# A change to a kernel

A Trainium2 kernel in raw Bass. Each change is traced through the code before it is run; then its result is given, and at the end why.

## The inputs

From the reference program:

~~~python
D_MODEL = 1024
BATCH = 1
SEQ = 2048
DEPTH = 1
DEC_BATCH = 1
DEC_SEQ = 32
PAST_LEN = 1024
CHUNK = 64
MIX_WIDTH = D_MODEL
D_POOL = MIX_WIDTH // 2
POOL_WINDOWS = (2, 4, 8, 16)
POOL_GROUPS = len(POOL_WINDOWS)
POOL_GC = D_POOL // POOL_GROUPS
POOL_HIST = max(POOL_WINDOWS) - 1
D_ATTN = MIX_WIDTH - D_POOL
HEAD_DIM = 64
N_HEADS = D_ATTN // HEAD_DIM
N_KV_HEADS = 2
KV_GROUP = N_HEADS // N_KV_HEADS
N_IDX_HEADS = 8
D_IDX = 32
TOPK_MAX = 256
Q_BLOCK = 128
NUM_BUCKETS = 32
MAX_DISTANCE = 1024
EPS = 1e-6
ATTN_SCALE = HEAD_DIM ** -0.5
INDEX_SCALE = (D_IDX ** -0.5) * (N_IDX_HEADS ** -0.5)
_IN_SIZES = (D_POOL, D_POOL, N_HEADS * HEAD_DIM, N_KV_HEADS * HEAD_DIM, N_KV_HEADS * HEAD_DIM,
             N_IDX_HEADS * D_IDX, D_IDX, N_IDX_HEADS, D_ATTN)
IN_COLS = sum(_IN_SIZES)
_SPLITS = tuple(int(s) for s in np.cumsum(_IN_SIZES)[:-1])
kernel_name = "hybrid_pool_dsa_streaming_step"
_drawn_inputs = setup_inputs
def setup_inputs(seed: int = 0) -> dict:
    key = jax.random.key(seed)
    ks = jax.random.split(key, 16)
    f32 = jnp.float32
    return {
        "x_prompt": jax.random.normal(ks[0], (BATCH, SEQ, D_MODEL), f32),
        "x_sample": jax.random.normal(ks[1], (DEC_BATCH, DEC_SEQ, D_MODEL), f32),
        "cache_k": jax.random.normal(ks[2], (DEPTH, DEC_BATCH, PAST_LEN, N_KV_HEADS, HEAD_DIM), f32),
        "cache_v": jax.random.normal(ks[3], (DEPTH, DEC_BATCH, PAST_LEN, N_KV_HEADS, HEAD_DIM), f32),
        "cache_kidx": jax.random.normal(ks[4], (DEPTH, DEC_BATCH, PAST_LEN, D_IDX), f32),
        "state_pool": jax.random.normal(ks[5], (DEPTH, DEC_BATCH, POOL_HIST, D_POOL), f32),
        "rel_bias": 0.5 * jax.random.normal(ks[6], (NUM_BUCKETS, N_HEADS), f32),
        "g_pre": 1.0 + 0.01 * jax.random.normal(ks[7], (DEPTH, D_MODEL), f32),
        "w_in": jax.random.normal(ks[8], (DEPTH, D_MODEL, IN_COLS), f32) * D_MODEL ** -0.5,
        "w_pool": jax.random.normal(ks[9], (DEPTH, POOL_GROUPS, POOL_GC, POOL_GC), f32) * POOL_GC ** -0.5,
        "pool_scale": 1.0 + 0.01 * jax.random.normal(ks[10], (DEPTH, D_POOL), f32),
        "w_out": jax.random.normal(ks[11], (DEPTH, MIX_WIDTH, D_MODEL), f32) * MIX_WIDTH ** -0.5,
        "g_post": 1.0 + 0.01 * jax.random.normal(ks[12], (DEPTH, D_MODEL), f32),
    }
def setup_inputs(seed=0):
    import zlib
    import numpy as np
    out = dict(_drawn_inputs(seed))
    spreads = {}
    factors = {}
    for name, (base, spread) in spreads.items():
        noise = np.random.default_rng([zlib.crc32(name.encode()), seed]).standard_normal(out[name].shape)
        drawn = base * np.exp(spread * noise) if base else spread * noise
        out[name] = __import__('jax').numpy.asarray(drawn.astype(out[name].dtype))
    for name, factor in factors.items():
        out[name] = (out[name] * factor).astype(out[name].dtype)
    return out
~~~

## The kernel

This version passes the check below. Parts that the changes do not touch are left out, as marked.

~~~python
from contextlib import ExitStack
import numpy as np
import concourse.bass as bass
from concourse import mybir
ALU = mybir.AluOpType
ACT = mybir.ActivationFunctionType
AX = mybir.AxisListType
F32 = mybir.dt.float32
F32R = mybir.dt.float32r
BF16 = mybir.dt.bfloat16
F16 = mybir.dt.float16
I32 = mybir.dt.int32
U32 = mybir.dt.uint32
P = 128
D = 1024
DC = D // P
SEQ, DEC, PAST = 2048, 32, 1024
CHUNK = 64
NPT = SEQ // P
ST = NPT
NT = NPT + 1
TOKENS = NT * P
DPOOL, NG = 512, 4
HIST = 15
UOFF = 16
NH, HD, NKV, GRP = 8, 64, 2, 4
NIH, DI = 8, 32
TOPK = 256
NBUCKETS = 32
# ... lines 30 to 34 left out
BIAS_TILES = 6
BIAS_W = BIAS_TILES * P
GLEN = BIAS_W + P - 1
# ... lines 38 to 45 left out
EARLY = range(TOPK // P, 6)
# ... lines 47 to 55 left out
def phase1_steps():
    steps = [("N", 0), ("N", 1), ("N", 2)]
# ... lines 58 to 73 left out
    def pool_part():
        while windows:
            b, g = windows.pop(0)
            steps.append(("PD", b, g))
            steps.append(("PL", b, g))
    for b, (t0, nt) in enumerate(BLOCKS):
# ... lines 80 to 85 stand in the diff
        ahead = [BLOCKS[b + 1][0] + i for i in range(min(3, BLOCKS[b + 1][1]))] if b + 1 < len(BLOCKS) else []
        if nt == 1:
# ... lines 88 to 128 left out
def number(steps):
    fa, fg, fd, fi = {}, {}, {}, {}
    for s in steps:
# ... lines 132 to 138 left out
        elif k in ("Q", "U"):
            fa[s] = len(fa)
        elif k in ("GB", "GA"):
            fg[s] = len(fg)
# ... lines 143 to 149 stand in the diff
    return fa, fg, fd, fi
def build(nc, A):
    ctx = ExitStack()
    with ctx:
        keep = {}
        def sb(stack, name, shape, dt):
            return stack.enter_context(nc.sbuf_tensor(name, shape, dt))
        def sem(name):
            return ctx.enter_context(nc.semaphore(name))
        def dram(name, shape, dt=F32):
            return nc.dram_tensor(name, shape, dt, kind="Internal").ap()
        q_dram = dram("q_scratch", (P, GRP, TOKENS))
        gb_dram = dram("gb_scratch", (P, GRP, TOKENS))
        ma_dram = dram("ma_scratch", (P, NG, TOKENS))
        s_dram = dram("s_scratch", (NT, P, SEQ))
        m_dram = dram("mask_scratch", (EARLY[-1] + 1, P, SEQ), BF16)
        g_dram = dram("bias_scratch", (NH, P, GLEN))
        k_dram = dram("sample_keys_scratch", (NKV, P, PAST + P))
# ... lines 168 to 179 stand in the diff
    n += 1
    dve.wait_ge(done, n)
    dve.tensor_scalar(y.bitcast(I32), ms.bitcast(I32), -0.5, MAGIC, ALU.mult, ALU.add).then_inc(done, 1)
    n += 1
    for _ in range(3):
        dve.wait_ge(done, n)
        dve.tensor_tensor(tmp, y, ms, ALU.mult).then_inc(done, 1)
# ... lines 187 to 197 left out
        self.above = sb(st, f"above{tiles}", [P, keys], BF16)
        self.reach = sb(st, f"reach{tiles}", [P, keys], BF16)
# ... lines 200 to 204 left out
    for s, unit in zip(scores, units):
# ... lines 206 to 234 left out
def choose(dve, done, n, B, i, s):
# ... lines 236 to 250 left out
    link(dve.tensor_tensor_scan(s, B.reach[:, 0:w], B.above[:, 0:w], 0.0, ALU.add, ALU.subtract))
    link(dve.tensor_tensor(B.above[:, 0:w], B.reach[:, 0:w], B.above[:, 0:w], ALU.add))
    dve.wait_ge(done, n)
    link(dve.scalar_tensor_tensor(B.reach[:, 0:w], s, B.room[:, col], B.above[:, 0:w],
# ... lines 255 to 261 stand in the diff
    norm_order = {s[1]: i for i, s in enumerate(x for x in steps if x[0] == "N")}
    pool_order = {s[1:]: i for i, s in enumerate(x for x in steps if x[0] == "PL")}
    with ExitStack() as st:
# ... lines 265 to 274 left out
        kq = sb(st, "kq", [P, 2, 552], F32)
        qs = sb(st, "qs", [P, NIH, 3 * DI], F32)
        ks = sb(st, "ks", [P, 3 * DI], F32)
        wi = sb(st, "wi", [P, 2, NIH], F32)
        qiT = sb(st, "qiT", [3 * DI, 2, NIH, P], F32R)
        kiT = sb(st, "kiT", [3 * DI, SEQ], F32R)
        relu = sb(st, "relu", [P, 2, 1024], F32)
        S = sb(st, "S", [P, 2, SEQ], F32)
# ... lines 283 to 285 left out
        U = sb(st, "U", [P, NG, UOFF + 512], F32)
        win = sb(st, "win", [P, 2, UOFF + 512], F32)
# ... lines 288 to 293 stand in the diff
        gpre_in = sem("gpre_in")
# ... lines 295 to 300 left out
        dve_chain = sem("dve_chain")
# ... lines 302 to 304 left out
        fd_full, fd_free = sem("fd_full"), sem("fd_free")
        fi_full, fi_free = sem("fi_full"), sem("fi_free")
        relu_used = sem("relu_used")
        split_done = sem("split_done")
# ... lines 309 to 314 left out
        d_ready = sem("d_ready")
# ... lines 316 to 322 stand in the diff
        g_slot = {s: i for i, s in enumerate(g_stores)}
        q_slot = {s: i for i, s in enumerate(x for x in steps if x[0] == "Q")}
        tm_order = {s[1]: i for i, s in enumerate(x for x in steps if x[0] == "TM")}
        n_kc = PAST // P
# ... lines 327 to 334 left out
        with nc.Block() as block:
            @block.sync
            def _(sp):
                def load_x(i, t):
                    if i >= 3:
                        prev = [u for u in norm_order if norm_order[u] == i - 3][0]
                        sp.wait_ge(fa_full, fa["H", prev, 1] + 1)
                    if t == ST:
                        sp.wait_ge(x_zeroed, 1)
                        sp.dma_start(xs[0:DEC, i % 3, :], A["x_sample"][0]).then_inc(x_in[i % 3], 16)
                    else:
                        sp.dma_start(xs[:, i % 3, :], A["x_prompt"][0, t * P:(t + 1) * P, :]).then_inc(x_in[i % 3], 16)
                order = sorted(norm_order, key=norm_order.get)
# ... lines 348 to 353 stand in the diff
                for c in range(DC):
                    sp.dma_start(W[:, c, 0:C_K], w_rows[c, :, 0:C_K]).then_inc(wb_in[c], 16)
                sp.dma_start(pscale[:], A["pool_scale"]).then_inc(small_in, 16)
# ... lines 357 to 368 stand in the diff
                    elif s[0] == "TM":
# ... lines 370 to 374 left out
                        kk = A[f"new_k_{new}"][0, 0, a:b].rearrange("t k d -> t (k d)")
# ... lines 376 to 424 left out
                    elif s[0] == "SM":
# ... lines 426 to 428 left out
                        sp.dma_start(m_dram[t, :, 0:n], B.reach[:, 0:n]).then_inc(m_out, 16)
                sp.wait_ge(m_out, 16 * len(EARLY))
                for i in range(2):
                    sp.wait_ge(kq_out[i], 48 * len(range(i, NT, 2)))
# ... lines 433 to 439 stand in the diff
                pool.memset(identb[:], 0.0).then_inc(ident_done, 1)
                pool.memset(onesb[:], 1.0).then_inc(ident_done, 1)
# ... lines 442 to 447 left out
                for s in steps:
                    if s == ("H", ST - 3):
                        i = norm_order[ST]
                        prev = [u for u in norm_order if norm_order[u] == i - 3][0]
                        pool.wait_ge(fa_full, fa["H", prev, 1] + 1)
                        pool.memset(xs[:, i % 3, :], 0.0).then_inc(x_zeroed, 1)
                    elif s[0] == "PL":
                        b, g = s[1:]
                        w = 2 << g
                        T = width(b)
# ... lines 458 to 466 left out
                        while step < w:
# ... lines 468 to 474 left out
                            src = dst
                            step *= 2
                            level += 1
                        if b == 0:
                            pool.wait_ge(win_chain, chain)
                            pool.tensor_tensor(src[:, UOFF:UOFF + HIST], src[:, UOFF:UOFF + HIST],
                                               fix[:, g, 0:HIST], ALU.mult).then_inc(win_chain, 1)
                            chain += 1
                        if b < len(BLOCKS) - 2:
                            pool.wait_ge(d_ready, k + 1)
# ... lines 485 to 491 stand in the diff
                        act.wait_ge(x_in[i % 3], 16 * (i // 3 + 1))
# ... lines 493 to 505 left out
                    elif s[0] == "TM":
                        t = s[1]
                        o = tm_order[t]
                        for part, (a, b) in enumerate(((0, 256), (256, 552))):
                            k = fa["TM", t, part]
# ... lines 511 to 517 stand in the diff
                    elif s[0] == "Q":
# ... lines 519 to 534 left out
                    elif s[0] in ("GB", "GA"):
                        k = fg[s]
                        T = width(s[1])
# ... lines 538 to 543 left out
                        else:
                            m = pool_order[s[1:]]
                            dst = sga[:, m % 2, 0:T]
                            if m >= 2:
                                prev = [u for u in pool_order if pool_order[u] == m - 2][0]
                                act.wait_ge(fd_free, fd["PL", *prev] + 1)
                        act.activation(dst, banks[2][:, 0:T], ACT.Tanh, scale=0.5).then_inc(fg_tanh, 1)
                    elif s[0] == "TR":
                        t = s[1]
# ... lines 553 to 568 stand in the diff
                        act.wait_ge(fi_full, k + 1)
                        if k >= 2:
                            act.wait_ge(relu_used, k - 1)
                        act.activation(relu[:, k % 2, 0:b - a], wide[k % 2][:, 0:b - a], ACT.Relu)\
                           .then_inc(fi_free, 1)
            @block.tensor
            def _(pe):
# ... lines 576 to 580 left out
                def fd_bank(key):
                    k = fd[key]
                    if k >= 1:
                        pe.wait_ge(fd_free, k)
                    return banks[3]
# ... lines 586 to 592 left out
                def score(_, t, h, c):
# ... lines 594 to 597 left out
                    pe.wait_ge(fd_free, fd["TR", t, 2] + 1)
                    for x in range(a, b, 512):
                        y = min(x + 512, b)
# ... lines 601 to 606 stand in the diff
                        t = s[1]
                        i = norm_order[t]
                        pe.wait_ge(h_ready, i + 1)
                        for half in range(2):
                            bank = fa_bank(("H", t, half))
                            for c in range(4):
                                col = (4 * half + c) * P
                                tr = pe.transpose(bank[:, c * P:(c + 1) * P], xs[:, i % 3, col:col + P], identf[:])
                            tr.then_inc(fa_full, 1)
                        last_h = fa["H", t, 1]
                    elif s[0] == "TM":
# ... lines 618 to 623 stand in the diff
                            pieces = inside[s][part * len(inside[s]) // 2:(part + 1) * len(inside[s]) // 2]
                            contract(bank[:, 0:b - a], lambda c: hT[:, c, tt:tt + P], lambda c: W[:, c, a:b], pieces)\
                                .then_inc(fa_full, 1)
                    elif s[0] in ("Q", "GA", "U", "GB"):
                        b, g = s[1:]
                        T = width(b)
                        if s[0] != "GB":
                            pe.wait_ge(w_scaled, 2 * DC)
                        if s[0] in ("GA", "GB"):
# ... lines 633 to 635 left out
                            bank, full = banks[2], fg_full
                        else:
                            bank, full = fa_bank(s), fa_full
                        base = {"Q": C_Q, "GA": C_GA, "U": C_U, "GB": C_GB}[s[0]] + g * P
                        contract(bank[:, 0:T], lambda c: W[:, c, base:base + P], lambda c: hT[:, c, 0:T],
                                 inside[s]).then_inc(full, 1)
                    elif s[0] == "TR":
# ... lines 643 to 651 stand in the diff
                                tr = pe.transpose(bank[0:3 * DI, h * P:(h + 1) * P], qs[:, 4 * half + h, :],
                                                  identf[:])
                            tr.then_inc(fd_full, 1)
                    elif s[0] == "KC":
                        j = s[1]
# ... lines 657 to 662 stand in the diff
                        for g in range(NG):
                            tr = pe.transpose(bank[:, g * 16:g * 16 + HIST], rows[:, g * P:(g + 1) * P],
                                              identf[0:HIST, 0:HIST])
                        tr.then_inc(fd_full, 1)
                    elif s[0] == "NP":
                        b = s[1]
                        bank = fd_bank(s)
                        last = UOFF + (512 if b < len(BLOCKS) - 1 else DEC)
                        for g in range(NG):
                            pe.wait_ge(fa_free, fa["U", b, g] + 1)
                            tr = pe.transpose(bank[0:HIST, g * P:(g + 1) * P], U[:, g, last - HIST:last], identf[:])
                        tr.then_inc(fd_full, 1)
                    elif s[0] == "PL":
                        b, g = s[1:]
                        T = width(b)
# ... lines 678 to 685 left out
            def _(dve):
# ... lines 687 to 689 left out
                def scale_w(sems, a, b):
                    dve.wait_ge(gpre_in, 16)
                    for c in range(DC):
# ... lines 693 to 698 stand in the diff
                        i = norm_order[t]
                        dve.wait_ge(ss_done, i + 1)
                        n = inverse_root(dve, dve_chain, n, small[:, 0:1], small[:, 1:2], small[:, 2:3],
# ... lines 702 to 707 left out
                    elif s[0] == "TM":
# ... lines 709 to 716 left out
                        if o >= 1:
                            dve.wait_ge(fd_full, fd["TR", o - 1, 2] + 1)
                        if t == ST:
# ... lines 720 to 725 stand in the diff
                        dve.tensor_copy(ks[:, 2 * DI:3 * DI].bitcast(F32R), ki).then_inc(split_done, 1)
                        if o >= 2:
# ... lines 728 to 735 stand in the diff
                    elif s[0] == "KC":
                        j = s[1]
                        dve.wait_ge(kc_in, 16)
                        if j == 0:
                            dve.wait_ge(fd_full, fd["TR", NPT - 1, 2] + 1)
                        else:
                            dve.wait_ge(fd_full, fd["KC", j - 1] + 1)
                        dve.tensor_copy(ks[:, 0:DI].bitcast(F32R), kc[:, j, :]).then_inc(kc_split, 1)
                        dve.tensor_copy(ks[:, 2 * DI:3 * DI].bitcast(F32R), kc[:, j, :]).then_inc(kc_split, 1)
# ... lines 745 to 747 left out
                        if j == 0:
                            last = ("I", NPT - 1, NIH - 1, len(score_chunks(NPT - 1)) - 1)
# ... lines 750 to 755 stand in the diff
                        dve.tensor_copy(U[:, :, 1:UOFF], banks[3][:, 0:64].rearrange("p (g r) -> p g r", g=NG)
                                        [:, :, 0:HIST]).then_inc(fd_free, 1)
                    elif s[0] == "NP":
                        dve.wait_ge(fd_full, fd[s] + 1)
                        dve.tensor_copy(rows[:], banks[3][0:HIST, :]).then_inc(fd_free, 1)
                    elif s[0] in ("GB", "GA"):
                        k = fg[s]
                        T = width(s[1])
                        dve.wait_ge(fg_tanh, k + 1)
                        if s[0] == "GB":
                            dst = gst[:, g_slot[s] % 2, 0:T]
# ... lines 767 to 770 left out
                    elif s[0] == "PD":
                        b, g = s[1:]
                        T = width(b)
# ... lines 774 to 777 left out
                    elif s[0] == "PL":
                        b, g = s[1:]
                        T = width(b)
# ... lines 781 to 803 left out
                    elif s[0] == "I":
# ... lines 805 to 818 left out
                        if h == NIH - 1 and c == len(score_chunks(t)) - 1:
# ... lines 820 to 836 left out
                            dve.wait_ge(dve_chain, n)
                            bits = unit[:, t:t + 1].bitcast(I32)
                            dve.tensor_scalar(bits, bits, EXPONENT, None, ALU.bitwise_and).then_inc(dve_chain, 1)
                            n += 1
                            dve.wait_ge(dve_chain, n)
                            dve.tensor_scalar(bits, bits, -1.0, INVERSE, ALU.mult, ALU.add).then_inc(dve_chain, 1)
                            n += 1
# ... lines 844 to 850 stand in the diff
    def group(p):
# ... lines 852 to 863 left out
        for kv in range(NKV):
# ... lines 865 to 868 left out
    def jobs(p):
        return [(t, kv, kt) for t in group(p) for kv in range(NKV) for kt in range(key_tiles(t))]
    def last_fl(t, kv=NKV - 1):
# ... lines 872 to 878 stand in the diff
    FIRST = next(p for p in range(NGR) if searched(p))
    def slot(p, i):
        return p % 2 * 2 + i
# ... lines 882 to 892 stand in the diff
        B = Search(sb, st, 2, SEQ)
        mask = sb(st, "mask", [P, 2, SEQ], BF16)
        act_junk = sb(st, "act_junk", [P, SEQ], BF16)
# ... lines 896 to 911 left out
        mxp = sb(st, "mxp", [P, NH, 4], F32)
# ... lines 913 to 943 stand in the diff
        mask_done = sem("mask_done")
# ... lines 945 to 955 left out
        with nc.Block() as block:
            @block.sync
            def _(sp):
# ... lines 959 to 966 left out
                def load_mask(t):
                    if t in EARLY:
                        sp.wait_ge(fl_full, last_fl(t - 2) + 1)
                        n = key_tiles(t) * P
                        sp.dma_start(mask[:, t % 2, 0:n], m_dram[t, :, 0:n]).then_inc(mask_in[t % 2], 16)
                def load_q(t):
                    if t >= NT:
                        return
                    if t >= 1:
                        sp.wait_ge(q_split, 2 * t)
                    for kv in range(NKV):
# ... lines 978 to 1014 stand in the diff
                    if p == NGR - 1:
                        sp.wait_ge(pv_step, last_fl(ST - 1) + 1)
                        for kv in range(NKV):
                            sp.dma_start(k2[kv][:, 0:NSK * P].bitcast(F32), k_dram[kv]).then_inc(ks_in, 16)
                            sp.dma_start(vx[:, 0:PAST // P, 2 * kv, :],
                                         A["cache_v"][0, 0, :, kv].rearrange("(j p) d -> p j d", p=P))\
                              .then_inc(ks_in, 16)
# ... lines 1022 to 1055 left out
            def _(pool):
                def low(t):
                    pool.wait_ge(q_split, 2 * t + 1)
                    if t >= 2:
# ... lines 1060 to 1067 stand in the diff
                    pool.wait_ge(plain_mask, 2 * t + 1)
                    pool.memset(mask[0:CHUNK, t, n - CHUNK:n], MASKED).then_inc(plain_mask, 1)
# ... lines 1070 to 1102 left out
            def _(act):
# ... lines 1104 to 1108 left out
                def take_sums(t, kv):
# ... lines 1110 to 1112 left out
                    own = slice(kv * HD, (kv + 1) * HD)
                    other = slice((1 - kv) * HD, (2 - kv) * HD)
                    act.activation(osum[own, t % 2], wide[0][own, kv * 512:(kv + 1) * 512], ACT.Copy)\
# ... lines 1116 to 1131 stand in the diff
                    nonlocal done
                    t = group(p)[i]
                    s = S[:, slot(p, i), 0:key_tiles(t) * P]
                    act.wait_ge(S_in[slot(p, i)], 16 * loads(p))
                    act.activation(s, s, ACT.Copy, scale=unit[:, t:t + 1]).then_inc(halved, 1)
# ... lines 1137 to 1168 left out
                for p in range(NGR + 1):
# ... lines 1170 to 1176 left out
                    def advance(k):
                        for _ in range(min(k, len(pieces))):
                            kind, *at = pieces.pop(0)
                            if kind == "S":
                                normalise_tile(ahead, *at)
                            elif kind == "count":
                                count_tile(ahead, *at)
# ... lines 1184 to 1191 stand in the diff
                                act.wait_ge(o_free, 4 * t + 2 * i)
                            act.activation(sq[:], wide[1][:, i * 512:(i + 1) * 512], ACT.Square,
# ... lines 1194 to 1201 left out
                    for at, (t, kv, kt) in enumerate(jobs(p)):
# ... lines 1203 to 1211 left out
                        if kt == key_tiles(t) - 1:
                            waiting.append((t, kv))
                            if kv == NKV - 1 and t + 2 < NT:
                                high(t + 2)
                    for w in waiting:
                        take_sums(*w)
# ... lines 1218 to 1236 stand in the diff
                        if t == ST:
                            pe.wait_ge(ks_in, 96)
# ... lines 1239 to 1309 left out
            def _(dve):
                n = 0
                def link(ins):
# ... lines 1313 to 1331 stand in the diff
                    nonlocal n
# ... lines 1333 to 1441 left out
    onehot = (bucket[None, :] == np.arange(NBUCKETS)[:, None]).astype(np.float32)
# ... lines 1443 to 1461 left out
    A = {n: nc.dram_tensor(n, a.shape, mybir.dt.from_np(a.dtype), kind="ExternalInput").ap() for n, a in arrays.items()}
    for n, shape in OUTPUTS.items():
        A[n] = nc.dram_tensor(n, shape, F32, kind="ExternalOutput").ap()
# ... lines 1465 to 1473 left out
~~~

## The check

Each version is built for the chip and then run in the instruction-level simulator with its race detector on. The run must end, and the outputs must be finite and agree with the reference within bounds. A version can fail by a data race, a semaphore race, a deadlock, NaN or inf, wrong values, a read of memory that it has not written, or a refusal by the build. The simulator fills memory that was never written with NaN and refuses most reads of bytes that still belong to an earlier tile. The race detector takes semaphore waits and drains, with what follows from them, as order. Queue order serves between TensorE's matmuls and transposes, except in the row-tile case below; on another engine it does not order a compute instruction's write after an earlier compute instruction's read, whatever the distance. It also counts as data races, when nothing orders them, two engines on one PSUM bank and 32-partition quadrant, reads included; two matmuls from different row tiles of one tiling mode into one bank and quadrant; and two Pool instructions in which different Q7 cores both read or both write the same 16 partitions, the cores being counted from each operand's start partition. A wait on an engine's compute instruction covers its earlier compute instructions. Most reads of SBUF or PSUM bytes last written under another tensor's name are refused, padding included.

## Change 1, to the kernel above

~~~diff
--- before.py
+++ after.py
@@ -80,6 +80,8 @@
         for i in range(nt):
             steps.append(("H", t0 + i))
             spread(1)
+            if 0 <= t0 + i - 4 < PAST // P:
+                steps.append(("CK", t0 + i - 4))
             seek()
             if i == 0 and nt == 4:
                 steps.append(("N", t0 + 3))
@@ -143,7 +145,7 @@
         elif k == "TR":
             for i in range(3):
                 fd["TR", s[1], i] = len(fd)
-        elif k in ("PL", "KC", "HIST", "NP"):
+        elif k in ("PL", "KC", "CK", "HIST", "NP"):
             fd[s] = len(fd)
         elif k == "I":
             fi[s] = len(fi)
@@ -168,12 +170,13 @@
         identf = sb(ctx, "identf", [P, P], F32)
         identb = sb(ctx, "identb", [P, P], BF16)
         onesb = sb(ctx, "onesb", [P, P], BF16)
-        kT = sb(ctx, "kT", [P, SEQ], F32)
+        k2 = [sb(ctx, f"k2_{kv}", [P, SEQ], F32R) for kv in range(NKV)]
         unit = sb(ctx, "unit", [P, NT], F32)
         banks = [ctx.enter_context(nc.psum_tensor(f"bank{i}", [P, 512], F32)) for i in range(4)]
         wide = [ctx.enter_context(nc.psum_tensor(f"wide{i}", [P, 1024], F32)) for i in range(2)]
-        phase1(nc, A, sb, sem, identf, identb, onesb, kT, unit, banks, wide, q_dram, gb_dram, ma_dram, s_dram, m_dram)
-        phase2(nc, A, sb, sem, identf, identb, onesb, kT, unit, banks, wide, q_dram, gb_dram, ma_dram, s_dram, m_dram,
+        phase1(nc, A, sb, sem, identf, identb, onesb, k2, unit, banks, wide, q_dram, gb_dram, ma_dram, s_dram, m_dram,
+               g_dram, k_dram)
+        phase2(nc, A, sb, sem, identf, identb, onesb, k2, unit, banks, wide, q_dram, gb_dram, ma_dram, s_dram, m_dram,
                g_dram, k_dram)
 def inverse_root(dve, done, n, ms, y, tmp, ss, scale):
     dve.tensor_scalar(ms, ss, scale, EPS, ALU.mult, ALU.add).then_inc(done, 1)
@@ -255,7 +258,8 @@
                                   ALU.is_gt, ALU.is_ge))
     dve.wait_ge(done, n)
     return n
-def phase1(nc, A, sb, sem, identf, identb, onesb, kT, unit, banks, wide, q_dram, gb_dram, ma_dram, s_dram, m_dram):
+def phase1(nc, A, sb, sem, identf, identb, onesb, k2, unit, banks, wide, q_dram, gb_dram, ma_dram, s_dram, m_dram,
+           g_dram, k_dram):
     steps, inside = phase1_steps()
     in_projection = {piece for pieces in inside.values() for piece in pieces}
     fa, fg, fd, fi = number(steps)
@@ -288,6 +292,13 @@
         B = Search(sb, st, 1, key_tiles(EARLY[-1]) * P)
         Se = sb(st, "Se", [P, key_tiles(EARLY[-1]) * P], F32)
         rows = sb(st, "rows", [HIST, DPOOL], F32)
+        relb = sb(st, "relb", [NBUCKETS, NH], F32)
+        nfar = sb(st, "nfar", [NH, 1], F32)
+        G = sb(st, "G", [NH, GLEN], F32)
+        onehot = relu[:].rearrange("p a n -> p (a n)")[0:NBUCKETS, 0:GLEN]
+        ck = sb(st, "ck", [P, 2, NKV * HD], F32)
+        kparts = sb(st, "kparts", [P, NKV, 2, HD], F32)
+        kst = sb(st, "kst", [P, 2, NKV, P], F32)
         x_in = [sem(f"x_in{i}") for i in range(3)]
         wa_in = [sem(f"wa_in{c}") for c in range(DC)]
         wb_in = [sem(f"wb_in{c}") for c in range(DC)]
@@ -316,7 +327,11 @@
         np_out = sem("np_out")
         hist_in = sem("hist_in")
         s_ready = sem("s_ready")
-        kT_done = sem("kT_done")
+        bias_in, g_full, nfar_done, g_exp, bias_out = (
+            sem(n) for n in ("bias_in", "g_full", "nfar_done", "g_exp", "bias_out"))
+        ck_in = [sem(f"ck_in{i}") for i in range(2)]
+        ck_split, kst_full = sem("ck_split"), sem("kst_full")
+        ks_out = [sem(f"ks_out{i}") for i in range(2)]
         Se_in, m_ready, m_out = sem("Se_in"), sem("m_ready"), sem("m_out")
         s_out = [sem(f"s_out{i}") for i in range(2)]
         g_stores = [s for s in steps if s[0] in ("GB", "PL")]
@@ -348,6 +363,8 @@
                 for i in range(3):
                     load_x(i, order[i])
                 sp.dma_start(gpre[:], A["g_pre"]).then_inc(gpre_in, 16)
+                sp.dma_start(onehot, A["bucket_onehot"]).then_inc(bias_in, 16)
+                sp.dma_start(relb[:], A["rel_bias"]).then_inc(bias_in, 16)
                 w_rows = A["w_in"][0].rearrange("(c p) n -> c p n", p=P)
                 for c in range(DC):
                     sp.dma_start(W[:, c, C_K:COLS], w_rows[c, :, C_K:COLS]).then_inc(wa_in[c], 16)
@@ -357,12 +374,30 @@
                 sp.dma_start(wpool[:], A["w_pool"][0].rearrange("g c d -> c g d")).then_inc(small_in, 16)
                 sp.dma_start(fix[:], A["pool_fix"]).then_inc(small_in, 16)
                 loaded = 3
-                n_tm = {0: 0, 1: 0}
+                def load_ck(j):
+                    if j >= 2:
+                        sp.wait_ge(ck_split, j - 1)
+                    sp.dma_start(ck[:, j % 2, :], A["cache_k"][0, 0, j * P:(j + 1) * P].rearrange("t k d -> t (k d)"))\
+                      .then_inc(ck_in[j % 2], 16)
+                load_ck(0)
+                load_ck(1)
+                def store_keys(j):
+                    sp.wait_ge(kst_full, j + 1)
+                    sp.dma_start(k_dram[:, :, j * P:(j + 1) * P].rearrange("k p n -> p k n"), kst[:, j % 2])\
+                      .then_inc(ks_out[j % 2], 16)
                 for s in steps:
                     if s[0] == "H":
                         if loaded < NT:
                             load_x(loaded, order[loaded])
                             loaded += 1
+                    elif s[0] == "CK":
+                        j = s[1]
+                        sp.wait_ge(fd_free, fd[s] + 1)
+                        store_keys(j)
+                        if j + 2 < PAST // P:
+                            load_ck(j + 2)
+                    elif s == ("TR", ST):
+                        store_keys(PAST // P)
                     elif s[0] == "HIST":
                         sp.wait_ge(fa_full, fa["H", ST - 2, 1] + 1)
                         sp.dma_start(kc, A["cache_kidx"][0, 0].rearrange("(j p) d -> p j d", p=P)).then_inc(kc_in, 16)
@@ -433,7 +468,9 @@
                     sp.wait_ge(gst_out[i], 16 * len(range(i, len(g_stores), 2)))
                     sp.wait_ge(qst_out[i], 16 * len(range(i, len(q_slot), 2)))
                     sp.wait_ge(s_out[i], 16 * len(range(2 + i, NT, 2)))
+                    sp.wait_ge(ks_out[i], 16 * len(range(i, PAST // P + 1, 2)))
                 sp.wait_ge(np_out, 32)
+                sp.wait_ge(bias_out, 16)
             @block.gpsimd
             def _(pool):
                 pool.memset(identf[:], 0.0).then_inc(ident_done, 1)
@@ -485,7 +522,20 @@
                             pool.tensor_copy(U[:, g, 1:UOFF], U[:, g, T + 1:T + UOFF]).then_inc(u_ready, 1)
             @block.scalar
             def _(act):
+                act.wait_ge(g_full, 1)
+                act.wait_ge(nfar_done, 1)
+                act.activation(G[:, 0:512], banks[2][0:NH, :], ACT.Exp, bias=nfar[:]).then_inc(g_exp, 1)
+                act.activation(G[:, 512:GLEN], banks[3][0:NH, 0:GLEN - 512], ACT.Exp, bias=nfar[:]).then_inc(g_exp, 1)
+                def store_parts(j):
+                    if j >= 2:
+                        act.wait_ge(ks_out[j % 2], 16 * (j // 2))
+                    return act.activation(kst[:, j % 2].rearrange("p k n -> p (k n)"), banks[3][:, 0:NKV * P], ACT.Copy)\
+                              .then_inc(kst_full, 1)
                 for s in steps:
+                    if s == ("TR", 0):
+                        act.wait_ge(g_exp, 2)
+                        act.dma_start(g_dram, G[:].rearrange("h (a n) -> h a n", a=1).broadcast_to([NH, P, GLEN]))\
+                           .then_inc(bias_out, 16)
                     if s[0] == "N":
                         t = s[1]
                         i = norm_order[t]
@@ -511,7 +561,7 @@
                             act.wait_ge(fa_full, k + 1)
                             if part == 0 and o >= 2:
                                 act.wait_ge(kq_out[o % 2], 48 * (o // 2))
-                                act.wait_ge(split_done, 5 * (o - 1))
+                                act.wait_ge(split_done, 6 * (o - 1))
                                 act.wait_ge(fd_full, fd["TR", o - 2, 0] + 1)
                             act.activation(kq[:, o % 2, a:b], banks[k % 2][:, 0:b - a], ACT.Copy)\
                                .then_inc(fa_free, 1)
@@ -553,16 +603,27 @@
                         k = fd["TR", t, 0]
                         act.wait_ge(fd_full, k + 1)
                         if t < NPT:
-                            act.activation(kT[:, t * P:(t + 1) * P], banks[3][:, 0:P], ACT.Copy).then_inc(kT_done, 1)
+                            for kv in range(NKV):
+                                act.activation(k2[kv][:, t * P:(t + 1) * P], banks[3][:, kv * P:(kv + 1) * P], ACT.Copy)
+                        else:
+                            store_parts(PAST // P)
                         at = place_of(t) * P
                         if t == ST:
                             act.wait_ge(fd_free, fd["KC", n_kc - 1] + 1)
-                        act.activation(kiT[:, at:at + P], banks[3][0:3 * DI, P:2 * P], ACT.Copy).then_inc(fd_free, 1)
+                        act.activation(kiT[:, at:at + P], banks[3][0:3 * DI, 2 * P:3 * P], ACT.Copy)\
+                           .then_inc(fd_free, 1)
                         for half in range(2):
                             act.wait_ge(fd_full, k + 2 + half)
                             act.activation(qiT[:, t % 2, 4 * half:4 * half + 4, :],
                                            banks[3][0:3 * DI, :].rearrange("p (h n) -> p h n", h=4), ACT.Copy)\
                                .then_inc(fd_free, 1)
+                    elif s[0] == "CK":
+                        act.wait_ge(fd_full, fd[s] + 1)
+                        j = s[1]
+                        if j >= 2:
+                            act.wait_ge(ks_out[j % 2], 16 * (j // 2))
+                        act.activation(kst[:, j % 2, 0], banks[3][:, 0:P], ACT.Copy).then_inc(kst_full, 1)
+                        act.activation(kst[:, j % 2, 1], banks[3][:, P:2 * P], ACT.Copy).then_inc(fd_free, 1)
                     elif s[0] == "I":
                         k = fi[s]
                         a, b = score_chunks(s[1])[s[3]]
@@ -601,6 +662,10 @@
                         mm = pe.matmul(wide[k % 2][:, x - a:y - a], qiT[:, t % 2, h, :], kiT[:, x:y],
                                        start=True, stop=True)
                     mm.then_inc(fi_full, 1)
+                pe.wait_ge(bias_in, 32)
+                pe.matmul(banks[2][0:NH, :], relb[:], onehot[:, 0:512], start=True, stop=True)
+                pe.matmul(banks[3][0:NH, 0:GLEN - 512], relb[:], onehot[:, 512:GLEN], start=True, stop=True)\
+                  .then_inc(g_full, 1)
                 pe.wait_ge(ident_done, 6)
                 for s in steps:
                     if s[0] == "H":
@@ -618,6 +683,7 @@
                         t = s[1]
                         tt = (t % 4) * P
                         pe.wait_ge(w_scaled, DC)
+                        pe.wait_ge(g_exp, 2)
                         for part, (a, b) in enumerate(((C_K, C_QI), (C_QI, C_GB))):
                             bank = fa_bank(("TM", t, part))
                             pe.wait_ge(fa_free, last_h + 1)
@@ -643,9 +709,11 @@
                         t = s[1]
                         o = tm_order[t]
                         bank = fd_bank(("TR", t, 0))
-                        pe.wait_ge(split_done, 5 * (o + 1))
-                        pe.transpose(bank[:, 0:P], kq[:, o % 2, 0:P], identf[:])
-                        pe.transpose(bank[0:3 * DI, P:2 * P], ks[:], identf[:]).then_inc(fd_full, 1)
+                        pe.wait_ge(split_done, 6 * (o + 1))
+                        for kv in range(NKV):
+                            pe.transpose(bank[:, kv * P:(kv + 1) * P], kparts[:, kv].rearrange("p a d -> p (a d)"),
+                                         identf[:])
+                        pe.transpose(bank[0:3 * DI, 2 * P:3 * P], ks[:], identf[:]).then_inc(fd_full, 1)
                         for half in range(2):
                             bank = fd_bank(("TR", t, 1 + half))
                             for h in range(4):
@@ -657,6 +725,13 @@
                         bank = fd_bank(s)
                         pe.wait_ge(kc_split, 3 * (j + 1))
                         pe.transpose(bank[0:3 * DI, 0:P], ks[:], identf[:]).then_inc(fd_full, 1)
+                    elif s[0] == "CK":
+                        bank = fd_bank(s)
+                        pe.wait_ge(ck_split, s[1] + 1)
+                        for kv in range(NKV):
+                            tr = pe.transpose(bank[:, kv * P:(kv + 1) * P], kparts[:, kv].rearrange("p a d -> p (a d)"),
+                                              identf[:])
+                        tr.then_inc(fd_full, 1)
                     elif s[0] == "HIST":
                         bank = fd_bank(s)
                         pe.wait_ge(hist_in, 16)
@@ -693,6 +768,17 @@
                         dve.wait_ge(sems[c], 16)
                         dve.tensor_scalar(W[:, c, a:b], W[:, c, a:b], gpre[:, c:c + 1], None, ALU.mult)\
                            .then_inc(w_scaled, 1)
+                dve.wait_ge(g_full, 1)
+                dve.tensor_scalar(nfar[:], banks[3][0:NH, GLEN - 513:GLEN - 512], -1.0, None, ALU.mult)\
+                   .then_inc(nfar_done, 1)
+                fd_step = sorted(fd, key=fd.get)
+                def split_keys(src, key):
+                    prev = [x for x in fd_step[:fd[key]] if x[0] == "CK" or (x[0] == "TR" and x[2] == 0)]
+                    if prev:
+                        dve.wait_ge(fd_full, fd[prev[-1]] + 1)
+                    dve.tensor_copy(kparts[:, :, 0, :].bitcast(F32R), src).then_inc(dve_chain, 1)
+                def split_low(src):
+                    return dve.tensor_tensor(kparts[:, :, 1, :], src, kparts[:, :, 0, :], ALU.subtract)
                 for s in steps:
                     if s[0] == "N":
                         t = s[1]
@@ -720,6 +806,8 @@
                             dve.wait_ge(fd_full, fd["KC", n_kc - 1] + 1)
                         qi = kq[:, o % 2, 256:512].rearrange("p (h d) -> p h d", h=NIH)
                         ki = kq[:, o % 2, 512:544]
+                        kk = kq[:, o % 2, 0:P].rearrange("p (k d) -> p k d", k=NKV)
+                        split_keys(kk, ("TR", t, 0))
                         dve.tensor_copy(qs[:, :, 0:DI].bitcast(F32R), qi).then_inc(dve_chain, 1)
                         dve.tensor_copy(qs[:, :, DI:2 * DI].bitcast(F32R), qi).then_inc(split_done, 1)
                         dve.tensor_copy(ks[:, 0:DI].bitcast(F32R), ki).then_inc(dve_chain, 1)
@@ -728,8 +816,9 @@
                             dve.wait_ge(s_ready, o - 1)
                         dve.tensor_scalar(wi[:, o % 2, :], kq[:, o % 2, 544:552], INDEX_SCALE, None, ALU.mult)\
                            .then_inc(split_done, 1)
-                        n += 2
+                        n += 3
                         dve.wait_ge(dve_chain, n)
+                        split_low(kk).then_inc(split_done, 1)
                         dve.tensor_tensor(qs[:, :, 2 * DI:3 * DI], qi, qs[:, :, 0:DI], ALU.subtract)\
                            .then_inc(split_done, 1)
                         dve.tensor_tensor(ks[:, DI:2 * DI], ki, ks[:, 0:DI], ALU.subtract).then_inc(split_done, 1)
@@ -750,6 +839,14 @@
                             dve.wait_ge(fi_full, fi[last] + 1)
                         dve.wait_ge(fd_full, fd[s] + 1)
                         dve.tensor_copy(kiT[:, j * P:(j + 1) * P], banks[3][0:3 * DI, 0:P]).then_inc(fd_free, 1)
+                    elif s[0] == "CK":
+                        j = s[1]
+                        dve.wait_ge(ck_in[j % 2], 16 * (j // 2 + 1))
+                        kk = ck[:, j % 2, :].rearrange("p (k d) -> p k d", k=NKV)
+                        split_keys(kk, s)
+                        n += 1
+                        dve.wait_ge(dve_chain, n)
+                        split_low(kk).then_inc(ck_split, 1)
                     elif s[0] == "HIST":
                         dve.wait_ge(fd_full, fd[s] + 1)
                         dve.wait_ge(d_ready, pool_order[len(BLOCKS) - 2, NG - 1] + 1)
@@ -844,7 +941,7 @@
                             blind, a = (slice(0, CHUNK), nk - CHUNK) if t < NPT else (slice(0, P), PAST + DEC)
                             dve.tensor_scalar(S[blind, t % 2, a:nk], S[blind, t % 2, a:nk], 0.0, small[blind, 3:4],
                                               ALU.mult, ALU.add).then_inc(s_ready, 1)
-def phase2(nc, A, sb, sem, identf, identb, onesb, kT, unit, banks, wide, q_dram, gb_dram, ma_dram, s_dram, m_dram,
+def phase2(nc, A, sb, sem, identf, identb, onesb, k2, unit, banks, wide, q_dram, gb_dram, ma_dram, s_dram, m_dram,
            g_dram, k_dram):
     groups = [(t, t + 1) for t in range(0, NPT, 2)] + [(ST,)]
     NGR = len(groups)
@@ -872,7 +969,6 @@
         return fl[t, kv, key_tiles(t) - 1]
     def last_fx(t):
         return fx[t, NH - 1, len(chunks(t)) - 1]
-    sample_keys = ((banks[2], 0, 4), (banks[3], 4, 8), (wide[1], 8, 9))
     NSK = PAST // P + 1
     def searched(p):
         return len(group(p)) > 0 and group(p)[0] > EARLY[-1]
@@ -882,11 +978,8 @@
     def loads(p):
         return (p - FIRST) // 2 + 1
     with ExitStack() as st:
-        k2 = [sb(st, f"k2_{kv}", [P, SEQ], F32R) for kv in range(NKV)]
         vx = sb(st, "vx", [P, NPT, 3, HD], F32)
         EB = sb(st, "EB", [P, NH, BIAS_W], F32)
-        relb = sb(st, "relb", [NBUCKETS, NH], F32)
-        nfar = sb(st, "nfar", [NH, 1], F32)
         wout = sb(st, "wout", [P, DC, D], F32)
         gpost = sb(st, "gpost", [P, D], F32)
         S = sb(st, "S2", [P, 4, SEQ], F32)
@@ -913,31 +1006,20 @@
         nmax = sb(st, "nmax", [P, NH], F32)
         ss2 = sb(st, "ss2", [P, NT, 2], F32)
         root = sb(st, "root", [P, 4, 2], F32)
-        klow = kT[:].bitcast(F32R)
-        osb = kT[:].rearrange("p (a n) -> p a n", a=2)
-        flat = wout[:].rearrange("p c n -> p (c n)")
-        ks_high = flat[:, 0:NSK * P].bitcast(F32R)
-        ks_low = flat[:, NSK * P:2 * NSK * P].bitcast(F32R)
-        ck = S[:, 1, 0:NSK * P].rearrange("p (j n) -> p j n", n=NKV * HD)
-        onehot = B.above[:].bitcast(F32)[0:NBUCKETS, 0:GLEN]
-        G = B.reach[:].bitcast(F32)[0:NH, 0:GLEN]
-        bias_in, bias_out = sem("bias_in"), sem("bias_out")
+        osb = sb(st, "osb", [P, 2, D], F32)
         eb_in = sem("eb_in")
-        ck_in, ck_zeroed = sem("ck_in"), sem("ck_zeroed")
+        vx_set = sem("vx_set")
         wout_in = sem("wout_in")
         S_in = [sem(f"S_in{i}") for i in range(4)]
         S_used = sem("S_used")
         mask_in = [sem(f"mask_in{i}") for i in range(2)]
         q_in, q_split = sem("q_in"), sem("q_split")
         v_in = sem("v_in")
-        k_split, k_low, k_moved = sem("k_split"), sem("k_low"), sem("k_moved")
-        ks_split, ks_lowered, ks_out, ks_in = sem("ks_split"), sem("ks_lowered"), sem("ks_out"), sem("ks_in")
+        ks_in = sem("ks_in")
         gb_in = [sem(f"gb_in{i}") for i in range(2)]
         ma_in = [sem(f"ma_in{i}") for i in range(2)]
         xr_in = [sem(f"xr_in{i}") for i in range(2)]
         y_out = [sem(f"y_out{i}") for i in range(2)]
-        g_full, nfar_done, g_exp = sem("g_full"), sem("nfar_done"), sem("g_exp")
-        ckt_full = sem("ckt_full")
         dk = sem("dk")
         enough_set = sem("enough_set")
         halved, cand_taken = sem("halved"), sem("cand_taken")
@@ -978,37 +1060,16 @@
                         for half in range(2):
                             sp.dma_start(q[half * HD:(half + 1) * HD, kv],
                                          q_dram[kv * HD:(kv + 1) * HD, :, t * P:(t + 1) * P]).then_inc(q_in, 16)
-                sp.dma_start(onehot, A["bucket_onehot"]).then_inc(bias_in, 16)
-                sp.dma_start(relb[:], A["rel_bias"]).then_inc(bias_in, 16)
                 load_q(0)
-                sp.wait_ge(ck_zeroed, 2)
-                sp.dma_start(ck[:, 0:PAST // P, :], A["cache_k"][0, 0].rearrange("(j p) k d -> p j (k d)", p=P))\
-                  .then_inc(ck_in, 16)
-                sp.dma_start(ck[0:DEC, PAST // P, :], A["new_k_sample"][0, 0].rearrange("t k d -> t (k d)"))\
-                  .then_inc(ck_in, 16)
+                sp.dma_start(EB[:], bass.AP(g_dram.tensor, P - 1, [[GLEN - 1, P], [P * GLEN, NH], [1, BIAS_W]]))\
+                  .then_inc(eb_in, 16)
+                sp.wait_ge(vx_set, 1)
                 for kv in range(NKV):
                     sp.dma_start(vx[:, :, 2 * kv, :],
                                  A["new_v_prompt"][0, 0, :, kv].rearrange("(j p) d -> p j d", p=P)).then_inc(v_in, 16)
-                sp.wait_ge(ckt_full, 3)
+                load_q(1)
                 load_S(FIRST)
                 load_S(FIRST + 1)
-                sp.wait_ge(k_low, 2)
-                sp.dma_start(k2[0][HD:P, :].bitcast(F32), klow[0:HD, :].bitcast(F32)).then_inc(k_moved, 16)
-                sp.dma_start(k2[1][0:HD, :].bitcast(F32), klow[HD:P, :].bitcast(F32)).then_inc(k_moved, 16)
-                sp.wait_ge(g_exp, 2)
-                sp.dma_start(g_dram, G.rearrange("h (a n) -> h a n", a=1).broadcast_to([NH, P, GLEN]))\
-                  .then_inc(bias_out, 16)
-                load_q(1)
-                sp.wait_ge(bias_out, 16)
-                sp.dma_start(EB[:], bass.AP(g_dram.tensor, P - 1, [[GLEN - 1, P], [P * GLEN, NH], [1, BIAS_W]]))\
-                  .then_inc(eb_in, 16)
-                sp.wait_ge(ks_lowered, 3)
-                for part, swap in ((ks_high, 0), (ks_low, 1)):
-                    for kv in range(NKV):
-                        at = (kv ^ swap) * HD
-                        sp.dma_start(k_dram[kv, at:at + HD, :], part[kv * HD:(kv + 1) * HD, :].bitcast(F32))\
-                          .then_inc(ks_out, 16)
-                sp.wait_ge(ks_out, 64)
                 sp.dma_start(wout[:], A["w_out"][0].rearrange("(c p) n -> p c n", p=P)).then_inc(wout_in, 16)
                 sp.dma_start(gpost[:], A["g_post"].broadcast_to([P, D])).then_inc(wout_in, 16)
                 for p in range(NGR + 2):
@@ -1060,8 +1121,7 @@
                         pool.wait_ge(fl_full, last_fl(t - 2) + 1)
                     pool.tensor_tensor(ql[:, t % 2], q[:], qh[:, t % 2].bitcast(F32), ALU.subtract)\
                         .then_inc(q_split, 1)
-                pool.memset(ck[:, PAST // P, :], 0.0).then_inc(ck_zeroed, 1)
-                pool.memset(vx[:], 2.0).then_inc(ck_zeroed, 1)
+                pool.memset(vx[:], 2.0).then_inc(vx_set, 1)
                 for t in range(TOPK // P):
                     n = key_tiles(t) * P
                     pool.memset(mask[:, t, 0:n], 0.0).then_inc(plain_mask, 1)
@@ -1116,16 +1176,7 @@
                        .then_inc(sums_out, 1)
                     act.activation(den[own, t % 2], wide[0][other, kv * 512:(kv + 1) * 512], ACT.Copy)\
                        .then_inc(sums_out, 1)
-                act.activation(k2[0][0:HD, :], kT[0:HD, :], ACT.Copy).then_inc(k_split, 1)
-                act.activation(k2[1][HD:P, :], kT[HD:P, :], ACT.Copy).then_inc(k_split, 1)
-                act.wait_ge(g_full, 1)
-                act.wait_ge(nfar_done, 1)
-                act.activation(G[:, 0:512], banks[0][0:NH, :], ACT.Exp, bias=nfar[:]).then_inc(g_exp, 1)
-                act.activation(G[:, 512:GLEN], banks[1][0:NH, 0:GLEN - 512], ACT.Exp, bias=nfar[:]).then_inc(g_exp, 1)
                 high(0)
-                for i, (src, a, b) in enumerate(sample_keys):
-                    act.wait_ge(ckt_full, i + 1)
-                    act.activation(ks_high[:, a * P:b * P], src[:, 0:(b - a) * P], ACT.Copy).then_inc(ks_split, 1)
                 high(1)
                 done = 0
                 def normalise_tile(p, i):
@@ -1184,8 +1235,6 @@
                             else:
                                 step_tiles(ahead, *at)
                     for t in group(p - 1):
-                        if t == 0:
-                            act.wait_ge(k_moved, 32)
                         for i in range(2):
                             act.wait_ge(o_full, 2 * t + i + 1)
                             if 2 * t + i:
@@ -1218,19 +1267,6 @@
                     advance(len(pieces))
             @block.tensor
             def _(pe):
-                pe.wait_ge(bias_in, 32)
-                pe.matmul(banks[0][0:NH, :], relb[:], onehot[:, 0:512], start=True, stop=True)
-                pe.matmul(banks[1][0:NH, 0:GLEN - 512], relb[:], onehot[:, 512:GLEN], start=True, stop=True)\
-                  .then_inc(g_full, 1)
-                pe.wait_ge(ck_in, 32)
-                for dst, a, b in sample_keys:
-                    for j in range(a, b):
-                        tr = pe.transpose(dst[:, (j - a) * P:(j - a + 1) * P], ck[:, j, :], identf[:])
-                    tr.then_inc(ckt_full, 1)
-                pe.wait_ge(g_exp, 2)
-                pe.wait_ge(ks_lowered, 3)
-                pe.wait_ge(k_split, 2)
-                pe.wait_ge(k_moved, 32)
                 def max_logits(t, h, c):
                     if h == 0 and c == 0:
                         pe.wait_ge(q_split, 2 * t + 1)
@@ -1313,19 +1349,6 @@
                     nonlocal n
                     ins.then_inc(dk, 1)
                     n += 1
-                dve.wait_ge(k_split, 2)
-                dve.tensor_tensor(klow[0:HD, :], kT[0:HD, :], k2[0][0:HD, :].bitcast(F32), ALU.subtract)\
-                   .then_inc(k_low, 1)
-                dve.tensor_tensor(klow[HD:P, :], kT[HD:P, :], k2[1][HD:P, :].bitcast(F32), ALU.subtract)\
-                   .then_inc(k_low, 1)
-                dve.wait_ge(g_full, 1)
-                dve.tensor_scalar(nfar[:], banks[1][0:NH, GLEN - 513:GLEN - 512], -1.0, None, ALU.mult)\
-                   .then_inc(nfar_done, 1)
-                for i, (src, a, b) in enumerate(sample_keys):
-                    dve.wait_ge(ks_split, i + 1)
-                    dve.tensor_tensor(ks_low[:, a * P:b * P], src[:, 0:(b - a) * P],
-                                      ks_high[:, a * P:b * P].bitcast(F32), ALU.subtract).then_inc(ks_lowered, 1)
-                dve.wait_ge(bias_out, 16)
                 def scores(p):
                     return [S[:, slot(p, i), 0:key_tiles(t) * P] for i, t in enumerate(group(p))]
                 def continue_search(p):
~~~

### Trace

1. The hunks in order.
- The schedule gains ("CK", t-4) after H of tiles 4..11, so j = 0..7; `number` gives each one fd slot.
- kT [P, SEQ] F32 becomes two k2 [P, SEQ] F32R in the outer context.
- Phase 1 gains relb, nfar, G, ck, kparts and kst, with onehot a view of relu. kT_done goes; the bias, ck, kst and ks_out semaphores arrive.
- SP loads onehot, relb and ck, and stores kst to k_dram. ACT computes G at the start, stores g_dram at ("TR", 0), and copies the parts out of banks[3].
- split_done goes from 5 to 6 per TM. PE does bias matmuls into banks[2] and [3] and transposes kparts.
- DVE makes nfar and the splits.
- Phase 2 loses the matching preamble; osb becomes a tensor of its own.

2. Start-up bias. PE waits `bias_in, 32`, writes banks[2] (512 columns) and banks[3] (895-512 = 383), and increments g_full. DVE reads column 895-513 = 382 of banks[3], inside the 383. ACT waits g_full and nfar_done, so ACT and DVE do not meet in banks[3]. PE waits `g_exp, 2` at its first TM. H uses the fa banks. Projections into banks[2] wait for `w_scaled, 2 * DC` against TM's DC. The printed lines show no fd or fg write ahead of the first TM, though lines 88 to 128 are left out.

3. onehot over relu: does the first Relu overwrite columns still being read? ACT passed `act.wait_ge(g_full, 1)` first, which covers both matmuls. The bytes are written by DMA under relu's own name. G is never rewritten after its two Exps, and `act.wait_ge(g_exp, 2)` precedes the DMA from ACT. SP ends phase 1 on `bias_out, 16`, so the EB load in phase 2 may drop its wait.

4. Counts at TM. Increments of split_done: second qs copy, second ks copy, wi, split_low, qs low, ks low: six. dve_chain: split_keys, first qs copy, first ks copy: three, matching `n += 3`. ACT at o = 2 waits 6, at o = 16 waits 90 = 6*15. PE waits 6*(o+1). At CK one chain increment, `n += 1`, then split_low raises ck_split. These agree.

5. ck and kst slots. j = 0, 1 load freely. At CK 0, SP issues load 2 after ck_split >= 1; at CK 5, load 7 after ck_split >= 6, which covers split 5, the last reader of slot 1. kst: j = 2 waits ks_out[0] >= 16; j = 8 (ST) waits 64, that is stores 0, 2, 4, 6. The final waits are 80 and 64 for five and four stores. Store j waits kst_full j+1, and for CK also fd_free, which covers the second copy. Nothing here can be met by other increments, because each slot has its own semaphore.

6. Can kparts be overwritten before PE reads it? `split_keys` waits for the last CK or TR,0 of lower fd number. For TM t+1 ahead of TR t that is TR t, and PE can reach it. If a CK stood between TM t and TR t, its fd number would be lower than TR t's, and the overwrite would be unordered. CK is appended just after H; where TR goes is in the left-out lines 88 to 128. This stays open, neither shown nor excluded.

7. Layout. kparts[:, kv] transposes to high on rows 0..63 and low on 64..127 for both kv. The old k2[1] had high on 64..127. q is loaded into both halves, `q[half * HD:(half + 1) * HD, kv]`, and `low` subtracts over all partitions, so a 128-row contraction gives the same sum. The logit matmuls are left out. The ST tile's rows past DEC come from zeroed xs, so its keys there are zero, as the removed ck memset made them.

8. PSUM. TR writes banks[3] columns 0..383, ACT copies 0..255 and 256..383, and fd_free is on the last copy, which covers the earlier ACT reads. CK is the same. SP stopping at CK waits only on work of that step or of earlier ones in the shared step order, so no cycle shows.

9. Space in phase 1, in bytes per partition. Printed allocations after the change:
- identities 1024, k2 2*8192 = 16384, unit 68: 17476.
- kq 4416, qs 3072, ks 384, wi 64: 25412.
- qiT, kiT, relu 3*8192: 49988.
- S 16384, U 8448, win 4224: 79044.
- above and reach at 768 keys 3072, Se 3072, rows 2048: 87236.
- relb 32, nfar 4, G 3580, ck 1024, kparts 1024, kst 2048: 94948.

10. Sizes whose declarations are hidden but whose uses are printed. W takes all 2600 columns for 8 chunks by a plain SP DMA; the Trainium skill's DMA page says a cast needs the GpSimd queue, so W is 4 bytes wide: 83200. hT holds 8 chunks of up to 512 columns against W: 16384. xs has three rows of 1024 F32: 12288. gst, two slots of 512 F32: 4096. wpool 4*128*4 = 2048. The sum is 94948 + 118016 = 212964. fix adds at least 4*15*4 = 240, making 213204; sga, a Q staging buffer, the pool difference buffer and gpre come on top, likely 8 KiB or more.

11. The limit. The Trainium skill's SBUF page gives 224 KiB active and about 208 KiB = 212992 usable after the descriptor scratch. 213204 is already over, before sga. The old sum was smaller by 8192 + 7712 = 15904: 197300 plus those buffers, which fits. So does the change free anything in phase 1? No: onehot alone is aliased, and kT's replacement is twice as large. In phase 2, k2 moves out and osb replaces kT, so the total there hardly moves. Whether the scratch is reserved in this build is not printed; without it the limit would be 229376 and phase 1 would probably fit.

12. Weighing. Synchronisation closes everywhere it is printed, apart from CK's place between TM and TR. The one fault with numbers behind it is phase 1's SBUF, about 16 KiB larger and past 208 KiB by the printed uses. It is met at allocation, before any instruction runs. The forecast is that the build refuses the kernel for lack of space. The remaining doubt is whether the 16 KiB scratch counts, and what the unseen declarations alias.

Verdict before the run: the build refuses it (chance of passing: 40 in 100).

### Result

The version passed the check. It also gave the right result on a Trainium2 chip.

## Why change 1 passed

A near version failed with a semaphore race:

~~~text
SemaphoreRace: DVE (I-4856) waits for semaphore $157 ck_in >= 48, which can be met by SP (I-134) (incremented it to 48) and also by SP (I-140) (incremented it to 64): on hardware the wait may pass after either.
~~~

From that version to this one (the hunks that bear on the fault; 5 others are left out):

~~~diff
--- before.py
+++ after.py
@@ -330,5 +330,6 @@
         bias_in, g_full, nfar_done, g_exp, bias_out = (
             sem(n) for n in ("bias_in", "g_full", "nfar_done", "g_exp", "bias_out"))
-        ck_in, ck_split, kst_full = sem("ck_in"), sem("ck_split"), sem("kst_full")
+        ck_in = [sem(f"ck_in{i}") for i in range(2)]
+        ck_split, kst_full = sem("ck_split"), sem("kst_full")
         ks_out = [sem(f"ks_out{i}") for i in range(2)]
         Se_in, m_ready, m_out = sem("Se_in"), sem("m_ready"), sem("m_out")
@@ -376,11 +377,11 @@
                 def load_ck(j):
                     if j >= 2:
-                        sp.wait_ge(ck_split, 2 * (j - 1))
+                        sp.wait_ge(ck_split, j - 1)
                     sp.dma_start(ck[:, j % 2, :], A["cache_k"][0, 0, j * P:(j + 1) * P].rearrange("t k d -> t (k d)"))\
-                      .then_inc(ck_in, 16)
+                      .then_inc(ck_in[j % 2], 16)
                 load_ck(0)
                 load_ck(1)
                 def store_keys(j):
-                    sp.wait_ge(kst_full, 2 * (j + 1))
+                    sp.wait_ge(kst_full, j + 1)
                     sp.dma_start(k_dram[:, :, j * P:(j + 1) * P].rearrange("k p n -> p k n"), kst[:, j % 2])\
                       .then_inc(ks_out[j % 2], 16)
@@ -839,5 +842,5 @@
                     elif s[0] == "CK":
                         j = s[1]
-                        dve.wait_ge(ck_in, 16 * (j + 1))
+                        dve.wait_ge(ck_in[j % 2], 16 * (j // 2 + 1))
                         kk = ck[:, j % 2, :].rearrange("p (k d) -> p k d", k=NKV)
                         split_keys(kk, s)
~~~

The likeliest break was the two-slot cache loads. The near version counted all loads on one `ck_in`. For j = 2, DVE waited for 48, while load 3 needed only `ck_split` to show that tile 1 was split. Loads 2 and 3 could therefore be in flight together. The message names this: `ck_in >= 48` can be met by I-134, reaching 48, or by I-140, reaching 64.

The change gives each slot a semaphore and waits `dve.wait_ge(ck_in[j % 2], 16 * (j // 2 + 1))`. For j = 2 that is 32 on slot 0. The next increment there is load 4, issued after `sp.wait_ge(ck_split, j - 1)`, that is 3. Only tile 2's `split_low(kk).then_inc(ck_split, 1)` raises it to 3, after DVE has passed its wait. At most one load per semaphore is pending.

The rule is in the message and in the Trainium skill's DMA page, which asks for one semaphore per in-flight slot because one DMA's engine completions can fill another's count. `ks_out` has the same form: store j + 2 needs a `kst_full` raised after ACT's wait for store j. The split counts of six and three also agree.

The trace in hindsight. The forecast drawn from steps 10 and 11 went wrong. Their addition is right (212964, then 213204), but several sizes were inferred from uses, and 212992 was taken as the allocator's limit. The excess was only 212 bytes, plus guessed buffers, against a figure the skill page gives as approximate; its physical 229376 left 16172 bytes. Step 11 itself said the reserve was not printed, yet step 12 made it the forecast. The pass shows that the real total fits; it does not show which assumption failed.

Step 6 misnamed its hazard. With a CK between TM t and TR t, `split_keys(kk, ("TR", t, 0))` would wait for that CK's transpose, whose split stands later on DVE: likely a hang before any overwrite (not run). The passing version has no such order.

Step 5 reached the right place, but separate semaphores alone are not enough; the `ck_split` wait finishes the argument.

Step 2 is false for GB. It writes banks[2] too, and `if s[0] != "GB":` exempts it from the `w_scaled, 2 * DC` wait. In the printed lines, a TM earlier on PE, with its `pe.wait_ge(g_exp, 2)`, would keep GB off the bias values that ACT still reads.

To carry over. When loads alternate between buffer slots, give each slot its own completion semaphore and check that the next load on that slot is issued only after the consumer has passed its wait for the previous one, or after the previous load is known to have completed. A space total built on inferred sizes and an approximate limit should not outweigh synchronisation that closes.
